# A change to a kernel

A Trainium2 kernel in Tile. Each change is traced through the code before it is run; then its result is given, and at the end why.

## The inputs

From the reference program:

~~~python
D_MODEL = 1024
BATCH = 1
SEQ = 1024
DEPTH = 1
N_M = 4
HD_M = 128
MW = N_M * HD_M
MLSTM_CHUNK = 128
CONV_W = 5
N_A = 4
HD_A = 64
AW = N_A * 2 * HD_A
D_MIX = MW + AW
Q_BLOCK = 128
REL_BUCKETS = 32
REL_MAX_DIST = 128
D_FF = 4 * D_MODEL
EPS = 1e-6
C_QK_M = 0
C_V_M = 2 * MW
C_O_M = 3 * MW
C_G = 4 * MW
C_Q_A = C_G + 4 * N_M
C_K_A = C_Q_A + AW
C_V_A = C_K_A + AW
D_IN = C_V_A + AW
kernel_name = 'hybrid_mlstm_diffattn_block'
_drawn_inputs = setup_inputs
def setup_inputs(seed: int = 0) -> dict:
    key = jax.random.key(seed)
    ks = jax.random.split(key, 20)
    f32 = jnp.float32
    nrm = lambda k, s, sc: jax.random.normal(k, s, f32) * sc
    forget_base = jnp.array([0.0, 1.0, 0.0, 1.0], f32)[:, None] * jnp.linspace(3.0, 6.0, N_M, dtype=f32)[None, :]
    return {
        'x': nrm(ks[0], (BATCH, SEQ, D_MODEL), 1.0),
        'norm1_g': 1.0 + nrm(ks[1], (DEPTH, D_MODEL), 0.02),
        'w_in': nrm(ks[2], (DEPTH, D_MODEL, D_IN), D_MODEL ** -0.5),
        'conv_w': nrm(ks[3], (DEPTH, CONV_W, 2 * MW), CONV_W ** -0.5),
        'conv_b': nrm(ks[4], (DEPTH, 2 * MW), 0.01),
        'gate_b': forget_base[None] + nrm(ks[5], (DEPTH, 4, N_M), 0.1),
        'mlstm_norm_g': 1.0 + nrm(ks[6], (DEPTH, MW), 0.02),
        'q_norm_g': 1.0 + nrm(ks[7], (DEPTH, HD_A), 0.02),
        'k_norm_g': 1.0 + nrm(ks[8], (DEPTH, HD_A), 0.02),
        'lambdas': nrm(ks[9], (DEPTH, 4, HD_A), 0.1),
        'diff_norm_g': 1.0 + nrm(ks[10], (DEPTH, AW), 0.02),
        'rel_bias': nrm(ks[11], (REL_BUCKETS, N_A), 0.5),
        'w_out': nrm(ks[12], (DEPTH, D_MIX, D_MODEL), D_MIX ** -0.5),
        'norm2_g': 1.0 + nrm(ks[13], (DEPTH, D_MODEL), 0.02),
        'w_ff1': nrm(ks[14], (DEPTH, D_MODEL, D_FF), D_MODEL ** -0.5),
        'w_ff2': nrm(ks[15], (DEPTH, D_FF, D_MODEL), D_FF ** -0.5),
    }
def setup_inputs(seed=0):
    import zlib
    import numpy as np
    out = dict(_drawn_inputs(seed))
    spreads = {}
    factors = {'conv_b': 8.0,
     'mlstm_norm_g': 7.942,
     'q_norm_g': 5.437,
     'k_norm_g': 5.831,
     'lambdas': 5.165,
     'diff_norm_g': 5.466,
     'norm2_g': 3.322}
    for name, (base, spread) in spreads.items():
        noise = np.random.default_rng([zlib.crc32(name.encode()), seed]).standard_normal(out[name].shape)
        drawn = base * np.exp(spread * noise) if base else spread * noise
        out[name] = __import__('jax').numpy.asarray(drawn.astype(out[name].dtype))
    for name, factor in factors.items():
        out[name] = (out[name] * factor).astype(out[name].dtype)
    return out
~~~

## The kernel

This version passes the check below. Parts that the changes do not touch are left out, as marked.

~~~python
# ... lines 1 to 3 stand in the diff
import concourse.tile as tile
from concourse import mybir
from concourse._compat import with_exitstack
from concourse.masks import make_identity
F32 = mybir.dt.float32
F32R = mybir.dt.float32r
AF = mybir.ActivationFunctionType
ALU = mybir.AluOpType
PSUM = bass.MemoryType.PSUM
P = 128
S = 1024
D = 1024
KT = D // P
NC = S // P
NH = 4
HB = 512
EPS = 1e-6
LAM_INIT = 0.8 - 0.6 * math.exp(-0.3 * 0)
BIG = 1e30
N_FF = 32
N_PAIR = N_FF // 2
N_FIRST = 6
NTOE = 1408
V_G1 = 0
V_CW = 8
V_CB = 48
V_MG = 56
V_DG = 60
V_G2 = 64
V_QG = 72
V_KG = 73
V_GI = 74
# ... lines 36 to 39 left out
def hybrid_block_kernel(ctx: ExitStack, tc: tile.TileContext, xT, w_v, w_kg, w_c, w_va, w_qa, w_o, w_1, w_2, vec, rel, onehot, outT):
    nc = tc.nc
    const = ctx.enter_context(tc.tile_pool(reuse_waits="tile", name="const", bufs=1))
    m_dram = tc.dram_tile([64, P], F32, name="m_dram")
    sc_dram = tc.dram_tile([64, P], F32, name="sc_dram")
    dec_dram = tc.dram_tile([64, 1], F32, name="dec_dram")
    bt_dram = tc.dram_tile([NH, 2048], F32, name="bt_dram")
    vm_dram = tc.dram_tile([NC, P, 512], F32, name="vm_dram")
    va_dram = tc.dram_tile([NC, P, 512], F32, name="va_dram")
# ... lines 49 to 51 left out
    y_dram = [[tc.dram_tile([P, HB], F32, name=f"y_dram{l}{n}") for n in range(KT)] for l in range(2)]
    x_dram = [tc.dram_tile([P, HB], F32, name=f"x_dram{c}") for c in range(N_FIRST)]
    g_dram = [[tc.dram_tile([2, P, HB], F32, name=f"g_dram{i}_{j}") for j in range(N_PAIR // 2)] for i in range(7)]
    mx_dram = [[tc.dram_tile([P, 2, HB], F32, name=f"mx_dram{h}{g}") for g in range(2)] for h in range(NH)]
    ident = const.tile([P, P], F32, name="ident")
    make_identity(nc, ident)
# ... lines 58 to 60 left out
    nc.sync.dma_start(vecs[:, 0:V_CW], vec[:, 0:V_CW])
    def vcol(i, n=1):
        return vecs[:, i : i + n]
# ... lines 64 to 72 left out
    def parameters():
        nc.vector.tensor_scalar(mg, vcol(V_MG, 4), 0.5 * math.sqrt(P), None, op0=ALU.mult)
        nc.vector.tensor_scalar(dg, vcol(V_DG, 4), math.sqrt(P) * (1.0 - LAM_INIT), None, op0=ALU.mult)
        nc.vector.tensor_scalar(g2, vcol(V_G2, 8), math.sqrt(D), None, op0=ALU.mult)
        nc.vector.tensor_scalar(nqk, vcol(V_QG), vcol(V_KG), -8.0, op0=ALU.mult, op1=ALU.mult)
        for i in range(2):
            l = vcol(V_LM + 128 * i, 64)
            nc.vector.tensor_tensor_reduce(
                l, l, vcol(V_LM + 128 * i + 64, 64), 1.0, 0.0, ALU.mult, ALU.add, lms[:, i : i + 1]
            )
        nc.scalar.activation(lms, lms, AF.Exp)
        nc.vector.tensor_tensor(nlam, lms[:, 1:2], lms[:, 0:1], op=ALU.subtract)
        nc.vector.tensor_scalar(nlam, nlam, -LAM_INIT, None, op0=ALU.add)
    decb = const.tile([P, 64], F32, name="decb")
    ucol = const.tile([P, 64], F32, name="ucol")
    wcol = const.tile([P, 64], F32, name="wcol")
    fcol = const.tile([P, 64], F32, name="fcol")
    actx = ExitStack()
    apool = actx.enter_context(tc.tile_pool(reuse_waits="tile", name="apool", bufs=1))
    hhi = [apool.tile([P, S], F32R, name=f"hhi{k}") for k in range(KT)]
    hlo = [apool.tile([P, S], F32R, name=f"hlo{k}") for k in range(KT)]
    rb = apool.tile([P, S], F32, name="rb")
    rcol = apool.tile([P, NC], F32, name="rcol")
    def split_tiles(pool, tag, bufs, raw_pool, raw_bufs, lo_eng, name, width=1024):
        raw = raw_pool.tile([P, width], F32, tag="raw", name=f"raw_{name}", bufs=raw_bufs)
        hi = pool.tile([P, width], F32R, tag=f"{tag}h", name=f"hi_{name}", bufs=bufs)
        lo = pool.tile([P, width], F32R, tag=f"{tag}l", name=f"lo_{name}", bufs=bufs)
        def load(src, at, n):
            sl = slice(at, at + n)
            nc.sync.dma_start(raw[:, sl], src[:, sl])
            with issued():
                nc.scalar.activation(hi[:, sl], raw[:, sl], AF.Copy)
            lo_eng.tensor_tensor(lo[:, sl], raw[:, sl], hi[:, sl].bitcast(F32), op=ALU.subtract)
        return hi, lo, load
    def split(pool, src, tag, raw_pool, bufs, raw_bufs, lo_eng, name):
        hi, lo, load = split_tiles(pool, tag, bufs, raw_pool, raw_bufs, lo_eng, name)
        load(src, 0, 1024)
        return hi, lo
    latest = [None]
    copied, earlier = [None], []
    def act(*args, **kw):
        copied[0] = nc.scalar.activation(*args, **kw).ins
    def issued():
        i = earlier[-4] if len(earlier) >= 4 else None
        return tc.issue_after(i) if i is not None else nullcontext()
    loaded = [None]
    def mm3(out, ahi, alo, bhi, blo, start, stop):
        nc.tensor.matmul(out, ahi, bhi, start=start, stop=False)
        nc.tensor.matmul(out, ahi, blo, start=False, stop=False)
        latest[0] = nc.tensor.matmul(out, alo, bhi, start=False, stop=stop).ins
    w2ctx, wctx = ExitStack(), ExitStack()
    wpools = [(w2ctx.enter_context(tc.tile_pool(reuse_waits="tile", name="wpool2", bufs=1)), 2)]
    wpools.append((wctx.enter_context(tc.tile_pool(reuse_waits="tile", name="wpool3", bufs=1)), 3))
    wturn = [0]
    def wstage(name, lo_eng):
# ... lines 128 to 133 stand in the diff
        return hi[:, 0:n], lo[:, 0:n]
    gctx = ExitStack()
    gp = gctx.enter_context(tc.tile_pool(reuse_waits="tile", name="gates", bufs=1, side="right"))
    kgctx = ExitStack()
    kgp = kgctx.enter_context(tc.tile_pool(reuse_waits="tile", name="kgp", bufs=1, side="right"))
    sctx = ExitStack()
    stp = sctx.enter_context(tc.tile_pool(reuse_waits="tile", name="start", bufs=2, side="right"))
    with tc.tile_pool(reuse_waits="tile", name="ps0", bufs=8, space=PSUM) as ps0:
        acc = stp.tile([P, S], F32, name="acc", bufs=1)
        pv = [ps0.tile([P, HB], F32, tag="pv", name=f"pv{t}") for t in range(NC)]
        for _ in range(12):
            nc.tensor.matmul(pv[0][:, 0:P], ones, ones, start=True, stop=True)
        for k in range(KT):
            parts = (4, 2)[k] if k < 2 else 1
            n = S // parts
            xt = stp.tile([P, S], F32, tag="xt", name=f"xt{k}", bufs=3)
            if k % 2 == 0:
                whi, wlo, wload = wstage(f"v{k}", nc.vector)
            for i in range(parts):
                sl = slice(i * n, (i + 1) * n)
                if k == 0 and i == 0:
                    wload(w_v[0], 0, HB)
                elif k > 1 and k % 2 == 0:
                    wload(w_v[k // 2], 0, 1024)
                load = nc.sync.dma_start(xt[:, sl], xT[k][:, sl])
                if k == 0 and i == parts - 1:
                    wload(w_v[0], HB, HB)
                nc.scalar.activation(hhi[k][:, sl], xt[:, sl], AF.Copy, scale=vcol(V_G1 + k))
                nc.vector.scalar_tensor_tensor(
                    hlo[k][:, sl], xt[:, sl], vcol(V_G1 + k), hhi[k][:, sl].bitcast(F32), op0=ALU.mult, op1=ALU.subtract
                )
            if k == 0:
                nc.gpsimd.tensor_tensor(acc, xt, xt, op=ALU.mult)
            else:
                sq = stp.tile([P, S], F32, tag="sq", name=f"sq{k}")
                if k < 2:
                    nc.gpsimd.tensor_tensor(sq, xt, xt, op=ALU.mult)
# ... lines 171 to 174 left out
            ops = [(hhi[k], whi), (hlo[k], whi), (hhi[k], wlo)]
            order = [(t, i) for i in range(3) for t in range(NC)] if k == 0 else [(t, i) for t in range(NC) for i in range(3)]
            for t, i in order:
                a, b = ops[i]
                nc.tensor.matmul(
                    pv[t], a[:, t * P : (t + 1) * P], b[:, o : o + HB], start=k == 0 and i == 0, stop=k == KT - 1 and i == 2
                )
            if k == 2:
                with tc.issue_after(load.ins):
                    nc.sync.dma_start(vecs[:, V_CW:], vec[:, V_CW:])
        parameters()
        vr = [stp.tile([P, S], F32, tag="xt" if i < 3 else "sq", name=f"vr{i}", bufs=3 if i < 3 else 2) for i in range(4)]
        vr = [vr[t // 2][:, (t % 2) * HB : (t % 2 + 1) * HB] for t in range(NC)]
        for t in range(NC):
            if t % 2 == 0:
                nc.scalar.activation(vr[t], pv[t], AF.Copy)
            else:
                nc.vector.tensor_copy(vr[t], pv[t])
    mctx = ExitStack()
    psM = mctx.enter_context(tc.tile_pool(reuse_waits="tile", name="psM", bufs=2, space=PSUM))
    psctxA = ExitStack()
    psA = psctxA.enter_context(tc.tile_pool(reuse_waits="tile", name="psA", bufs=2, space=PSUM))
    pending = []
    rate = [1, 1]
    def step():
        rate[1] += rate[0]
        n = int(rate[1])
        rate[1] -= n
        with tc.issue_after(latest[0]):
            while n > 0 and pending:
                try:
                    next(pending[0])
                    n -= 1
                except StopIteration:
                    pending.pop(0)
# ... lines 210 to 215 stand in the diff
        p = psA.tile([P, S], F32, tag="pj", name=f"pj_{name}")
        for half in range(2):
            sl = slice(half * HB, (half + 1) * HB)
            for k in range(KT):
                kk = slice(k * P, (k + 1) * P)
                mm3(p[:, sl], whi[:, kk], wlo[:, kk], hhi[k][:, sl], hlo[k][:, sl], k == 0, k == KT - 1)
                if k % 4 == 3:
                    step()
        return p
    def head_norm(pool, src, z, t, name):
        zt = z
        nc.scalar.activation(zt.rearrange("p (a b) -> p a b", a=src.shape[1]), src, AF.Copy, scale=rcol[:, t : t + 1])
        sq = pool.tile([P, 8, 64], F32, tag="zsq", name=f"zsq{name}{t}", bufs=2)
        nc.scalar.activation(sq.rearrange("p a b -> p (a b)"), zt, AF.Square)
        ss = pool.tile([P, 8], F32, tag="zss", name=f"zss{name}{t}", bufs=2)
        nc.vector.tensor_reduce(ss, sq, axis=mybir.AxisListType.X, op=ALU.add)
        last = nc.vector.tensor_scalar(ss, ss, 64 * EPS, None, op0=ALU.add)
        rsqrt(ss, ss, 8)
        with tc.issue_after(last.ins):
            norm_end()
        z8 = zt.rearrange("p (a b) -> p a b", b=64)
        ends.append(lambda: nc.vector.tensor_tensor(z8, z8, ss[:, :, None].to_broadcast([P, 8, 64]), op=ALU.mult))
    ends = []
    def norm_end():
        if ends:
            ends.pop()()
    def head_turn(pool, tag, bufs, z, g, is_q):
        dst = q_dram if is_q else k_dram
        yield
        if is_q or g == 1:
            yield
        for h in range(NH):
            p = psM.tile([P, HB], F32, tag="sA", name=f"pz{is_q}{g}{h}")
            for t in range(4):
                nc.tensor.transpose(p[:, t * P : (t + 1) * P], z[:, t, h * P : (h + 1) * P], ident)
            zz = pool.tile([P, 2, HB], F32, tag=tag, name=f"zz{is_q}{g}{h}", bufs=bufs).bitcast(F32R)
            if is_q:
                pr = p.rearrange("p (b t) -> p b t", t=P)[:, :, ::-1]
                zv = zz.rearrange("p i (b t) -> p i b t", t=P)
                act(zv[:, 0], pr, AF.Copy, scale=nqk)
                nc.vector.scalar_tensor_tensor(
                    zv[:, 1], pr, nqk, zv[:, 0].bitcast(F32), op0=ALU.mult, op1=ALU.subtract
                )
            else:
                act(zz[:, 0], p, AF.Copy)
                nc.vector.tensor_tensor(zz[:, 1], p, zz[:, 0].bitcast(F32), op=ALU.subtract)
            for m in range(2):
                nc.scalar.dma_start(
                    dst[h][g][:, m] if is_q else dst[h][g][:, :, m, :].rearrange("i p t -> p i t"),
                    zz[m * 64 : m * 64 + 64].bitcast(F32),
                )
            yield
            if bufs == 2:
                yield
    def distance_bias():
# ... lines 271 to 274 left out
        nc.scalar.activation(rts[:, 0], rt, AF.Copy)
        nc.vector.tensor_tensor(rts[:, 1], rt, rts[:, 0].bitcast(F32), op=ALU.subtract)
        yield
        for i in range(4):
            sl = slice(i * HB, (i + 1) * HB)
            oh = kgp.tile([32, HB], F32R, tag="oh", name=f"oh{i}", bufs=3)
            nc.gpsimd.dma_start(oh, onehot[:, sl])
            bt = kgp.tile([NH, HB], F32, tag="bt", name=f"bt{i}", bufs=2)
            pb = psM.tile([P, HB], F32, tag="sA", name=f"pbt{i}")
            for j in range(2):
                nc.tensor.matmul(pb[0:32, :], rts[:, j], oh, start=j == 0, stop=j == 1)
            nc.scalar.activation(bt, pb[0:NH, :], AF.Copy)
            nc.scalar.dma_start(bt_dram[:, sl], bt)
            yield
    def first_norms():
        pc = psM.tile([P, HB], F32, tag="sA", name="prc")
        for t in range(NC):
# ... lines 292 to 301 left out
    z1 = gp.tile([P, 4, HB], F32, name="z1")
    zs = [kgp.tile([P, 4, HB], F32, tag="z", name=f"z{i}", bufs=2) for i in range(2)]
    pkg = {}
    for t in range(NC):
        if t < NC - 1:
            ts = (t,) if t < NC - 2 else (t, t + 1)
            for a in ts:
                pkg[a] = psA.tile([P, 2, HB], F32, tag="pj", name=f"pkg{a}")
            for n, (k, a, j) in enumerate((k, a, j) for k in range(KT) for a in ts for j in range(2)):
                tt = slice(a * P, (a + 1) * P)
                hi, lo = wkg[k // 2]
# ... lines 313 to 325 left out
                pb = psM.tile([P, HB], F32, tag="sA", name=f"prb{i}")
# ... lines 327 to 334 left out
    def gates():
        pt = psM.tile([P, HB], F32, tag="sA", name="pgt")
# ... lines 337 to 344 left out
        nc.scalar.activation(w, w, AF.Exp, scale=-1.0)
# ... lines 346 to 363 left out
        for rows, st in dirs:
            nc.vector.tensor_tensor_scan(b[rows, ::st], ft[rows, ::st], zero[rows, ::st], 0.0, op0=ALU.add, op1=ALU.add)
        nc.vector.tensor_tensor(u, it, b, op=ALU.subtract)
        for rows, st in dirs:
# ... lines 368 to 371 left out
        for (rows, _), at in zip(dirs, (P - 1, 0)):
# ... lines 373 to 377 left out
        pe = psM.tile([P, HB], F32, tag="sA", name="pe")
        for i in range(2):
            nc.tensor.matmul(pe[0:1, i * 64 : i * 64 + 64], tails[:, i : i + 1], ident[0:64, 0:64], start=True, stop=True)
            nc.gpsimd.memset(er[i], BIG if i == 0 else -BIG)
# ... lines 382 to 397 left out
        yield
        yield
        pm = psM.tile([P, HB], F32, tag="sA", name="pm")
# ... lines 401 to 405 left out
        nc.sync.dma_start(m_dram, mt)
        sc = w
        nc.scalar.activation(sc, mt, AF.Exp, bias=mp, scale=-1.0)
        nc.sync.dma_start(sc_dram, sc)
        nml = gp.tile([64, 1], F32, name="nml")
        for (rows, _), at in zip(dirs, (P - 1, 0)):
            nc.vector.tensor_scalar(nml[rows, :], mt[rows, at : at + 1], -1.0, None, op0=ALU.mult)
        dec = gp.tile([64, 1], F32, name="dec")
        nc.scalar.activation(dec, mp, AF.Exp, bias=nml)
        nc.sync.dma_start(dec_dram, dec)
        ws = u1
        nc.scalar.activation(ws, u, AF.Exp, bias=nml)
        fl = b
        nc.vector.tensor_tensor(fl, b, mt, op=ALU.add)
        nc.scalar.activation(fl, fl, AF.Exp, bias=lnk[0:64, :], scale=-1.0)
        yield
        pt = psM.tile([P, HB], F32, tag="sA", name="pt")
        for i, (src, dst) in enumerate(((u, ucol), (ws, wcol), (fl, fcol))):
            nc.tensor.transpose(pt[:, i * 64 : i * 64 + 64], src, ident[0:64, 0:64])
            nc.vector.tensor_copy(dst, pt[:, i * 64 : i * 64 + 64])
        nc.sync.dma_start(decb, bass.AP(tensor=dec_dram.tensor, offset=dec_dram.offset, ap=[[0, P], [1, 64]]))
    def row_block(src, name, lo_eng, done):
        w = [wsplit(src[i], f"{name}{i}", lo_eng) for i in range(4)]
        for tp in range(NC // 2):
            p = psA.tile([P, S], F32, tag="pj", name=f"p{name}{tp}")
            last = tp == NC // 2 - 1
            order = [(j, k) for k in range(KT) for j in range(2)] if last else [(j, k) for j in range(2) for k in range(KT)]
            for n, (j, k) in enumerate(order):
                t = 2 * tp + j
                tt = slice(t * P, (t + 1) * P)
                o = (k % 2) * HB
                mm3(
                    p[:, j * HB : (j + 1) * HB], hhi[k][:, tt], hlo[k][:, tt],
                    w[k // 2][0][:, o : o + HB], w[k // 2][1][:, o : o + HB], k == 0, k == KT - 1,
                )
                if n % 4 == 3:
                    step()
            for j in range(2):
                done(2 * tp + j, p[:, j * HB : (j + 1) * HB])
    norm_end()
    pending.append(head_turn(kgp, "zz", 3, zs[1], 1, False))
    pending.append(gates())
    zs.append(kgp.tile([P, 4, HB], F32, tag="z", name="z2", bufs=2))
    def qa_done(t, p):
        head_norm(kgp, p[:, None, :], (zs[2] if t < 4 else z1)[:, t % 4], t, "q")
        if t == 4:
            pending.append(distance_bias())
            pending.append(head_turn(kgp, "zz", 3, zs[2], 0, True))
# ... lines 454 to 574 stand in the diff
            flv = fcol.rearrange("p (d r) -> p r d", d=2)[:, h * 8 + 4 * g : h * 8 + 4 * g + 4, :]
# ... lines 576 to 615 stand in the diff
    mctx.close()
    wctx.close()
    wpools.pop()
    bctx = ExitStack()
    tpool = bctx.enter_context(tc.tile_pool(reuse_waits="tile", name="tpool", bufs=1, side="right"))
    mix = [[None] * KT for _ in range(2)]
    mix[0][NH:] = [tpool.tile([P, 2, HB], F32R, name=f"mix0{NH + h}") for h in range(NH)]
    spctx = ExitStack()
    spool = spctx.enter_context(tc.tile_pool(reuse_waits="tile", name="spool", bufs=1))
    psctx = ExitStack()
    psB = psctx.enter_context(tc.tile_pool(reuse_waits="tile", name="psB", bufs=1, space=PSUM))
    for tag, bufs in (("pl", 2), ("pav", 1), ("pw", 1)):
        psB.tile([P, S if tag == "pl" else HB], F32, tag=tag, name=f"{tag}_first", bufs=bufs)
    def output_gates():
        for h in range(NH):
            whi, wlo = wsplit(w_c[8 + h], f"o{h}", nc.vector if h < 2 else nc.gpsimd)
            for g in range(2):
                sl = slice(g * HB, (g + 1) * HB)
                p = psB.tile([P, HB], F32, tag="pw", name=f"po{h}{g}")
                for k in range(KT):
                    kt = slice(k * P, (k + 1) * P)
                    mm3(p, whi[:, kt], wlo[:, kt], hhi[k][:, sl], hlo[k][:, sl], k == 0, k == KT - 1)
                    if k == 3:
                        yield
                mf = spool.tile([P, HB], F32, tag="mf", name=f"mfo{h}{g}")
                loaded[0] = nc.sync.dma_start(mf, mf_dram[h][g]).ins
                so = spool.tile([P, HB], F32, tag="so", name=f"so{h}{g}")
                nc.vector.tensor_tensor(so, p, rb[:, sl], op=ALU.mult)
                nc.scalar.activation(so, so, AF.Tanh, scale=0.5)
                nc.vector.scalar_tensor_tensor(so, so, 1.0, mf, op0=ALU.add, op1=ALU.mult)
                mm = spool.tile([P, 2, HB], F32R, tag="mm", name=f"mm{h}{g}")
                nc.scalar.activation(mm[:, 0], so, AF.Copy)
                nc.gpsimd.tensor_tensor(mm[:, 1], so, mm[:, 0].bitcast(F32), op=ALU.subtract)
                nc.gpsimd.dma_start(mx_dram[h][g], mm.bitcast(F32))
                yield
    class Item:
        pass
    items = []
    for half in range(2):
        for h in range(NH):
            head = Item()
            for qi in range(4):
                it = Item()
                it.h, it.half, it.qi, it.qb, it.head = h, half, qi, 4 * half + qi, head
                items.append(it)
    def att_load(it):
        h, half, hd = it.h, it.half, it.head
# ... lines 663 to 665 left out
        hd.kk = tpool.tile([P, 2, S], F32R, tag="kk", name=f"kk{half}{h}", bufs=2)
        for g in range(2):
            nc.gpsimd.dma_start(
                hd.kk[:, :, g * HB : (g + 1) * HB], k_dram[h][g].rearrange("i p m t -> (i p) m t")
            )
        hd.toe = tpool.tile([P, NTOE], F32, tag="toe", name=f"toe{half}{h}", bufs=2)
        first = h * 2048 + 128 * (4 - 4 * half)
        nc.sync.dma_start(hd.toe, bass.AP(tensor=bt_dram.tensor, offset=bt_dram.offset + first, ap=[[1, P], [1, NTOE]]))
        hd.v = tpool.tile([P, NC, P], F32, tag="v", name=f"v{half}{h}", bufs=2)
        nc.sync.dma_start(hd.v, va_dram[:, :, h * P : (h + 1) * P].rearrange("c p v -> p c v"))
    def att_logits(it):
# ... lines 677 to 679 left out
        for m in range(2):
            pl = psB.tile([P, S], F32, tag="pl", name=f"pl{qb}{h}{m}", bufs=2)
            for i in range(2):
                for kh in range(2):
                    sl = slice(kh * HB, (kh + 1) * HB)
                    nc.tensor.matmul(
                        pl[:, sl], hd.q[:, m, i, qi * P : (qi + 1) * P], hd.kk[:, m, sl], start=i == 0, stop=i == 1
                    )
            lt = tpool.tile([P, S], F32, tag=f"l{m}", name=f"l{qb}{h}{m}", bufs=3)
# ... lines 689 to 694 left out
    def att_weights(it):
# ... lines 696 to 702 left out
        for j2 in range(2):
# ... lines 704 to 706 left out
            at = tpool.tile([P, HB], F32, tag="at", name=f"at{qb}{h}{j2}", bufs=4)
# ... lines 708 to 712 left out
    def att_product(it):
# ... lines 714 to 716 left out
        for c in range(NC):
            at = it.ats[c // 4][:, (c % 4) * P : (c % 4 + 1) * P]
            nc.tensor.matmul(pav[:, 0:P], at, it.head.v[:, c], start=c == 0, stop=c == NC - 1)
        it.on = tpool.tile([P, P], F32, tag="on", name=f"on{qb}{h}", bufs=6)
# ... lines 721 to 726 left out
        h, half = items[0].h, items[0].half
# ... lines 728 to 741 left out
    def out_product(half, psum):
        sl = slice(half * HB, (half + 1) * HB)
        acc[half] = opool.tile([P, HB], F32, tag="yacc", name=f"yacc{half}")
        order = (0, 1, 2, 3, 4, 5, 6, 7) if half == 0 else (4, 5, 6, 0, 1, 2, 3, 7)
        ps, ws = {}, {}
        def load(n):
            if n < KT:
                ws[n] = split(opool, w_o[n], "wo", opool, 3, 2, nc.gpsimd if half == 0 else nc.vector, f"wo{half}{n}")
        def part(n, first, end):
# ... lines 751 to 758 left out
            for j in range(first, end):
                k = order[j]
                kt = slice(k * P, (k + 1) * P)
# ... lines 762 to 806 left out
    rate[0] = 1
    for _ in range(5):
        step()
    rate[0] = 0.8
    for n in range(35):
# ... lines 812 to 820 left out
        if n == 14:
            drain()
# ... lines 823 to 825 left out
            ypool = ctx.enter_context(tc.tile_pool(reuse_waits="tile", name="ypool", bufs=1))
# ... lines 827 to 829 left out
            opool = cctx.enter_context(tc.tile_pool(reuse_waits="tile", name="opool", bufs=1))
# ... lines 831 to 840 left out
    drain()
# ... lines 842 to 851 left out
    mpool2 = mctx2.enter_context(tc.tile_pool(reuse_waits="tile", name="mpool2", bufs=1, side="right"))
    y1pool = mctx2.enter_context(tc.tile_pool(reuse_waits="tile", name="y1pool", bufs=1, side="right"))
    xctx = ExitStack()
    xpool = xctx.enter_context(tc.tile_pool(reuse_waits="tile", name="xpool", bufs=1, side="right"))
    yq.append([y1pool.tile([P, 2, HB], F32, tag=f"y1_{j}", name=f"y1_{j}") for j in range(KT // 2)])
# ... lines 857 to 859 left out
    def cut_hi(dst, src, idx=slice(None)):
        nc.scalar.activation(dst[0][idx], src, AF.Copy)
    def cut_lo(dst, src, idx=slice(None)):
        nc.vector.tensor_tensor(dst[1][idx], src, dst[0][idx].bitcast(F32), op=ALU.subtract)
# ... lines 864 to 893 left out
    psF = ctx.enter_context(tc.tile_pool(reuse_waits="tile", name="psF", bufs=1, space=PSUM))
    norms = row_norms(0)
    next(norms)
    for n, _ in enumerate(work):
# ... lines 898 to 909 left out
    x2pool = fctx.enter_context(tc.tile_pool(reuse_waits="tile", name="x2pool", bufs=1))
    xf |= {i: parts(x2pool, f"x{i}", [P, 4, HB]) for i in (3, 6, 5, 7, 4)}
    order = ctx.enter_context(ExitStack())
    order.enter_context(tc.manual_schedule())
    table = []
    def when(t, f, *args):
        table.append((t, len(table), f, args))
    bank = {}
    def product(p, wf, wi, i, start, stop):
        for k in range(4):
            kt = slice(k * P, (k + 1) * P)
            wh, wl = (x[wi][:, kt] for x in wf)
# ... lines 922 to 932 left out
    at = lambda i: (slice(None), i)
# ... lines 934 to 950 left out
    for c in range(N_PAIR):
        begin[c] = t
        last = (1, 6, 2, 5, 7, 3, 4)
# ... lines 954 to 959 left out
    sub, add = ALU.subtract, ALU.add
    def mlp_tile(tag, c, bufs=1):
        return mpool2.tile([P, HB], F32, tag=tag, name=f"{tag}_{c}", bufs=bufs)
    def store(i, c, src, eng=nc.sync):
        eng.dma_start(g_dram[i - 1][c // 2][c % 2], src)
    def relu2(t, src=None, to=None):
# ... lines 966 to 1132 left out
    def open_za():
        xctx.close()
        zpools["a"] = mctx2.enter_context(tc.tile_pool(reuse_waits="tile", name="zapool", bufs=1, side="right"))
    def open_z():
        fctx.close()
        zpools["z"] = ctx.enter_context(tc.tile_pool(reuse_waits="tile", name="zpool", bufs=1))
    when(ends_at[2, N_PAIR - 1], open_za)
    when(T2, open_z)
    def z_tile(name, tag, bufs=1, pool="z"):
# ... lines 1142 to 1176 left out
    def z_step(s):
# ... lines 1178 to 1185 left out
        for b, n in loop:
            p = banks[x + n]
            nn = slice(n * P, (n + 1) * P)
            wh, wl = (t[:, b, nn] for t in z_part(s)[0])
# ... lines 1190 to 1260 left out
    for _, _, f, args in sorted(table, key=lambda x: x[:2]):
        f(*args)
    mctx2.close()
def _onehot():
    import numpy as np
    first = [1, 2, 3, 4, 5, 6, 7, 8, 12, 16, 23, 32, 46, 64, 91]
# ... lines 1267 to 1272 left out
def kernel(x, norm1_g, w_in, conv_w, conv_b, gate_b, mlstm_norm_g, q_norm_g, k_norm_g, lambdas,
# ... lines 1274 to 1305 left out
        "w_c": ctile(cols),
# ... lines 1307 to 1316 left out
    arrays, args = {}, []
    for name, a in ins.items():
        arrays[f"in_{name}_dram"] = a
        args.append(nc.dram_tensor(f"in_{name}_dram", a.shape, mybir.dt.from_np(a.dtype), kind="ExternalInput").ap())
# ... lines 1321 to 1326 left out
~~~

## The check

Each version is built for the chip and then run in the instruction-level simulator with its race detector on. The run must end, and the outputs must be finite and agree with the reference within bounds. A version can fail by a data race, a semaphore race, a deadlock, NaN or inf, wrong values, a read of memory that it has not written, or a refusal by the build. The simulator fills memory that was never written with NaN and refuses most reads of bytes that still belong to an earlier tile. Tile gives a tile its slot at its first write; tiles of one tag take their slots in the order in which the code first writes them, while other ready work may be reordered; a deadlock over slots is found when the kernel is built.

## Change 1, to the kernel above

~~~diff
--- before.py
+++ after.py
@@ -1,3 +1,4 @@
+import heapq
 import math
 from contextlib import ExitStack, nullcontext
 import concourse.bass as bass
@@ -128,6 +129,13 @@
         pool, bufs = wpools[0 if len(wpools) == 1 or wturn[0] % 5 < 2 else 1]
         wturn[0] += 1
         return split_tiles(pool, "w", bufs, wpools[0][0], 2, lo_eng, name, 1056)
+    def w_tiles(name):
+        pool, bufs = wpools[0 if len(wpools) == 1 or wturn[0] % 5 < 2 else 1]
+        wturn[0] += 1
+        raw = wpools[0][0].tile([P, 1056], F32, tag="raw", name=f"raw_{name}", bufs=2)
+        hi = pool.tile([P, 1056], F32R, tag="wh", name=f"hi_{name}", bufs=bufs)
+        lo = pool.tile([P, 1056], F32R, tag="wl", name=f"lo_{name}", bufs=bufs)
+        return hi, lo, raw
     def wsplit(src, name, lo_eng=None, n=1024):
         hi, lo, load = wstage(name, lo_eng or nc.gpsimd)
         load(src, 0, n)
@@ -210,6 +218,15 @@
     def drain():
         while pending:
             step()
+    clock, table, made = [0.0], [], []
+    def when(t, f, *args):
+        heapq.heappush(table, (t, len(made), f, args))
+        made.append(t)
+    def tick():
+        clock[0] += 1
+        while table and table[0][0] < clock[0]:
+            _, _, f, args = heapq.heappop(table)
+            f(*args)
     def proj(src, name):
         earlier.append(copied[0])
         whi, wlo = wsplit(src, name)
@@ -454,121 +471,178 @@
     row_block(w_qa, "qa", nc.vector, qa_done)
     norm_end()
     pj0 = proj(w_c[0], "c0")
+    ahead = {n: wsplit(w_c[c], f"c{c}") for n, c in ((1, 4), (2, 1))}
     drain()
     kgctx.close()
     mpctx = ExitStack()
     mpool = mpctx.enter_context(tc.tile_pool(reuse_waits="tile", name="mpool", bufs=1, side="right"))
-    pending.append(head_turn(mpool, "qs", 2, z1, 1, True))
     pad = mpool.tile([P, S + 4], F32, name="pad")
     nc.gpsimd.memset(pad[:, 0:2], 0.0)
     nc.gpsimd.memset(pad[:, S + 2 : S + 4], 0.0)
-    def conv(c, tag):
-        p = pj0 if c == 0 else proj(w_c[c], f"c{c}")
-        xp = pad
-        nc.vector.tensor_tensor(xp[:, 2 : S + 2], p, rb, op=ALU.mult)
-        y = mpool.tile([P, S], F32, tag=tag, name=f"{tag}{c}", bufs=2)
-        cw = V_CW + 5 * c
-        nc.scalar.activation(y, xp[:, 0:S], AF.Identity, bias=vcol(V_CB + c), scale=vcol(cw))
+    E = mybir.EngineType
+    order = ExitStack()
+    order.enter_context(tc.manual_schedule(engines={E.PE, E.DVE, E.Activation, E.Pool}))
+    O = dict(
+        Q1=0.3, Q2=0.9, Q3=1.5, Q4=2.1, QS=3.1,
+        K1=0.3, K2=0.9, K3=1.5, K4=2.1, KS=3.1,
+        VA=-6.0, EL=-2.0, A0=0.5, A1=1.5, X0=2.0, X1=3.0, X2=4.0, X3=5.0,
+        P0=6.2, P1=7.2, D0=8.3, D1=9.3, D2=10.3, D3=11.3, D4=12.3, D5=13.3, D6=14.3, D7=15.3, B0=16.4, B1=17.4,
+        S0=8.8, S1=10.8, U0=9.6, U1=11.6,
+        T0=17.6, T1=18.3, T2=19.0, T3=19.7, T4=20.4, T5=21.1, T6=21.8, T7=22.5,
+        N0=20.0, N1=22.8, R0=21.5, R1=24.3, F0=23.0, F1=25.8, M0=25.0, M1=27.8, W0=-12.0, W1=-8.0, W2=-6.5, V0=-6.0, WV=4.0,
+        Z0=1.5, Z1=3.0, Z2=4.5, Z3=6.0,
+    )
+    fill = [4, 1, 5, 2, 6, 3, 7, 8, 9, 10, 11]
+    O.update(globals().get("_OVR", {}))
+    fill = O.pop("fill", fill)
+    begin_at = {x: 8 * n for n, x in enumerate(fill)}
+    end_at = {x: t + 8 for x, t in begin_at.items()}
+    end_at[0] = 0
+    W, PJ = {}, {0: pj0}
+    need = []
+    for x in fill:
+        if x < 8:
+            need.append((begin_at[x], x))
+        elif not any(y >= 8 for _, y in need):
+            need += [(begin_at[x], y) for y in range(8, 12)]
+    W[4], W[1] = ahead[1], ahead[2]
+    def w_room(x):
+        W[x] = w_tiles(f"w{x}")
+        nc.sync.dma_start(W[x][2][:, 0:1024], w_c[x] if x < 8 else w_va[x - 8])
+    def w_hi(x):
+        hi, _, raw = W[x]
+        act(hi[:, 0:1024], raw[:, 0:1024], AF.Copy)
+    def w_lo(x):
+        hi, lo, raw = W[x]
+        nc.gpsimd.tensor_tensor(lo[:, 0:1024], raw[:, 0:1024], hi[:, 0:1024].bitcast(F32), op=ALU.subtract)
+    late = 0
+    for t, x in need:
+        if x in W:
+            continue
+        late = max(t + (O["V0"] + (x - 8) * O["WV"] if x >= 8 else 0), late)
+        when(late + O["W0"], w_room, x)
+        when(late + O["W1"], w_hi, x)
+        when(late + O["W2"], w_lo, x)
+    def conv(h, x, at, pre):
+        tag = "q" if x < 4 else "k"
+        y = {}
+        cw = V_CW + 5 * x
+        def first():
+            y[0] = mpool.tile([P, S], F32, tag=tag, name=f"{tag}{x}", bufs=2)
+            nc.vector.tensor_tensor(pad[:, 2 : S + 2], PJ[x], rb, op=ALU.mult)
+            act(y[0], pad[:, 0:S], AF.Identity, bias=vcol(V_CB + x), scale=vcol(cw))
+        def tap(j):
+            nc.vector.scalar_tensor_tensor(y[0], pad[:, j : j + S], vcol(cw + j), y[0], op0=ALU.mult, op1=ALU.add)
+        def silu():
+            act(y[0], y[0], AF.Silu)
+        when(at, first)
         for j in range(1, 5):
-            nc.vector.scalar_tensor_tensor(y, xp[:, j : j + S], vcol(cw + j), y, op0=ALU.mult, op1=ALU.add)
-        nc.scalar.activation(y, y, AF.Silu)
+            when(at + O[f"{pre}{j}"], tap, j)
+        when(at + O[f"{pre}S"], silu)
         return y
-    turns = []
-    def mlstm(h, q, k):
-        va = mpool.tile([P, NC, 129], F32, tag="va", name=f"va{h}", bufs=2)
-        nc.gpsimd.memset(va[:, :, 128:129], 1.0)
-        nc.sync.dma_start(va[:, :, 0:128], vm_dram[:, :, h * P : (h + 1) * P].rearrange("c p v -> p c v"))
-        st = mpool.tile([P, NC, 2, 129], F32, tag="st", name=f"st{h}")
+    def mlstm(h, q, k, at):
+        V = {}
         idx = lambda d, c: d * 32 + h * 8 + c
-        kts = []
-        for g in range(2):
+        def piece(name, f, *args):
+            when(at + O[name], f, *args)
+        def values():
+            V["va"] = va = mpool.tile([P, NC, 129], F32, tag="va", name=f"va{h}", bufs=2)
+            nc.gpsimd.memset(va[:, :, 128:129], 1.0)
+            nc.sync.dma_start(va[:, :, 0:128], vm_dram[:, :, h * P : (h + 1) * P].rearrange("c p v -> p c v"))
+        def load():
+            for g in range(2):
+                V["e", g] = mpool.tile([P, 2, HB], F32, tag="e", name=f"e{h}{g}", bufs=2)
+                V["qs", g] = mpool.tile([P, 2, HB], F32, tag="qs", name=f"qs{h}{g}", bufs=2)
+                for src, dst in ((m_dram, V["e", g]), (sc_dram, V["qs", g])):
+                    nc.sync.dma_start(
+                        dst,
+                        bass.AP(
+                            tensor=src.tensor, offset=src.offset + (h * 8 + 4 * g) * P,
+                            ap=[[0, P], [32 * P, 2], [1, HB]],
+                        ),
+                    )
+        def ev(g, d):
+            return V["e", g][:, d, :].rearrange("p (c t) -> p c t", t=P)
+        def select(g):
+            for d in range(2):
+                sg = 1 if d == 0 else -1
+                nc.gpsimd.affine_select(
+                    ev(g, d), ev(g, d), pattern=[[0, 4], [sg, P]], compare_op=ALU.is_ge, fill=BIG, base=0,
+                    channel_multiplier=-sg,
+                )
+        def exps(g, d):
+            for i in range(4):
+                j = idx(d, 4 * g + i)
+                act(ev(g, d)[:, i, :], ev(g, d)[:, i, :], AF.Exp, bias=ucol[:, j : j + 1], scale=-1.0)
+        def keys(g):
             pk = psM.tile([P, HB], F32, tag="sA", name=f"pk{h}{g}")
             for i in range(4):
                 c = 4 * g + i
-                nc.tensor.transpose(pk[:, i * P : (i + 1) * P], k[:, c * P : (c + 1) * P], ident)
-            kt = mpool.tile([P, HB], F32, tag="kt", name=f"kt{h}{g}", bufs=2)
+                nc.tensor.transpose(pk[:, i * P : (i + 1) * P], k[0][:, c * P : (c + 1) * P], ident)
+            V["kt", g] = kt = mpool.tile([P, HB], F32, tag="kt", name=f"kt{h}{g}", bufs=2)
             act(kt, pk, AF.Copy)
-            kts.append(kt)
-        yield
-        for g in range(2):
-            for i in range(4):
-                c = 4 * g + i
-                d0, d1 = (0 if c < NC - 1 else 1), (2 if c > 0 else 1)
-                wv = mpool.tile([P, 2, 129], F32, tag="wv", name=f"wv{h}{c}", bufs=4)
-                for d in range(d0, d1):
-                    nc.vector.tensor_scalar(
-                        wv[:, d, :], va[:, c, :], wcol[:, idx(d, c) : idx(d, c) + 1], 1.0, op0=ALU.mult, op1=ALU.mult
-                    )
-                pd = psM.tile([P, 2, 129], F32, tag="tot", name=f"pd{h}{c}")
-                nc.tensor.matmul(
-                    pd[:, d0:d1, :], kts[g][:, i * P : (i + 1) * P], wv[:, d0:d1, :], start=True, stop=True
+        def state(c):
+            if c == 0:
+                V["st"] = mpool.tile([P, NC, 2, 129], F32, tag="st", name=f"st{h}", bufs=2)
+            st, va = V["st"], V["va"]
+            d0, d1 = (0 if c < NC - 1 else 1), (2 if c > 0 else 1)
+            wv = mpool.tile([P, 2, 129], F32, tag="wv", name=f"wv{h}{c}", bufs=4)
+            for d in range(d0, d1):
+                nc.vector.tensor_scalar(
+                    wv[:, d, :], va[:, c, :], wcol[:, idx(d, c) : idx(d, c) + 1], 1.0, op0=ALU.mult, op1=ALU.mult
                 )
-                if c == 0:
-                    nc.vector.tensor_copy(st[:, 1, 0, :], pd[:, 0, :])
-                elif c < NC - 1:
-                    nc.vector.scalar_tensor_tensor(
-                        st[:, c + 1, 0, :], st[:, c, 0, :], decb[:, idx(0, c) : idx(0, c) + 1], pd[:, 0, :],
-                        op0=ALU.mult, op1=ALU.add,
-                    )
-                if c > 0:
-                    act(st[:, c - 1, 1, :], pd[:, 1, :], AF.Copy)
-                if i % 2 == 1 and c < NC - 1:
-                    yield
-        for c in range(NC - 2, 0, -1):
-            nc.vector.scalar_tensor_tensor(
-                st[:, c - 1, 1, :], st[:, c, 1, :], decb[:, idx(1, c) : idx(1, c) + 1], st[:, c - 1, 1, :],
-                op0=ALU.mult, op1=ALU.add,
+            pd = psM.tile([P, 2, 129], F32, tag="tot", name=f"pd{h}{c}")
+            i = c % 4
+            nc.tensor.matmul(
+                pd[:, d0:d1, :], V["kt", c // 4][:, i * P : (i + 1) * P], wv[:, d0:d1, :], start=True, stop=True
             )
-        es = []
-        for g in range(2):
-            e = mpool.tile([P, 2, HB], F32, tag="e", name=f"e{h}{g}", bufs=2)
-            qs = mpool.tile([P, 2, HB], F32, tag="qs", name=f"qs{h}{g}", bufs=2)
-            for src, dst in ((m_dram, e), (sc_dram, qs)):
-                nc.sync.dma_start(
-                    dst,
-                    bass.AP(
-                        tensor=src.tensor, offset=src.offset + (h * 8 + 4 * g) * P,
-                        ap=[[0, P], [32 * P, 2], [1, HB]],
-                    ),
+            V["pd", c] = pd
+            if c > 0:
+                act(st[:, c - 1, 1, :], pd[:, 1, :], AF.Copy)
+        def forward(c):
+            st, pd = V["st"], V.pop(("pd", c))
+            if c == 0:
+                nc.vector.tensor_copy(st[:, 1, 0, :], pd[:, 0, :])
+            elif c < NC - 1:
+                nc.vector.scalar_tensor_tensor(
+                    st[:, c + 1, 0, :], st[:, c, 0, :], decb[:, idx(0, c) : idx(0, c) + 1], pd[:, 0, :],
+                    op0=ALU.mult, op1=ALU.add,
                 )
-            for d in range(2):
-                sg = 1 if d == 0 else -1
-                ev = e[:, d, :].rearrange("p (c t) -> p c t", t=P)
-                nc.gpsimd.affine_select(
-                    ev, ev, pattern=[[0, 4], [sg, P]], compare_op=ALU.is_ge, fill=BIG, base=0, channel_multiplier=-sg
+        def backward(first):
+            st = V["st"]
+            for c in range(first, first - 3, -1):
+                nc.vector.scalar_tensor_tensor(
+                    st[:, c - 1, 1, :], st[:, c, 1, :], decb[:, idx(1, c) : idx(1, c) + 1], st[:, c - 1, 1, :],
+                    op0=ALU.mult, op1=ALU.add,
                 )
-                for i in range(4):
-                    j = idx(d, 4 * g + i)
-                    act(ev[:, i, :], ev[:, i, :], AF.Exp, bias=ucol[:, j : j + 1], scale=-1.0)
+        def scores(g):
             ps = psM.tile([P, HB], F32, tag="sA", name=f"ps{h}{g}")
             for i in range(4):
                 sl = slice((4 * g + i) * P, (4 * g + i + 1) * P)
-                nc.tensor.matmul(ps[:, i * P : (i + 1) * P], k[:, sl], q[:, sl], start=True, stop=True)
+                nc.tensor.matmul(ps[:, i * P : (i + 1) * P], k[0][:, sl], q[0][:, sl], start=True, stop=True)
+            e = V["e", g]
             nc.vector.tensor_tensor(e, ps[:, None, :].to_broadcast([P, 2, HB]), e, op=ALU.mult)
+        def scaled(g):
+            qs = V["qs", g]
             nc.vector.tensor_tensor(
-                qs, q[:, None, g * HB : (g + 1) * HB].to_broadcast([P, 2, HB]), qs, op=ALU.mult
+                qs, q[0][:, None, g * HB : (g + 1) * HB].to_broadcast([P, 2, HB]), qs, op=ALU.mult
             )
-            es.append((e, qs))
-        yield
-        if turns:
-            yield from turns.pop()
-        tos = []
-        for g in range(2):
-            e, qs = es[g]
-            to = mpool.tile([P, 4, 2, 129], F32, tag="to", name=f"to{h}{g}", bufs=2)
-            for i in range(4):
-                c = 4 * g + i
-                sl = slice(i * P, (i + 1) * P)
-                pt = psM.tile([P, 2, 129], F32, tag="tot", name=f"tot{h}{c}")
-                for d in range(2):
-                    inter = (c > 0) if d == 0 else (c < NC - 1)
-                    nc.tensor.matmul(pt[:, d, :], e[:, d, sl], va[:, c, :], start=True, stop=not inter)
-                    if inter:
-                        nc.tensor.matmul(pt[:, d, :], qs[:, d, sl], st[:, c, d, :], start=False, stop=True)
-                act(to[:, i], pt, AF.Copy)
-                if i == 1:
-                    yield
-            nd = mpool.tile([P, 16], F32, tag="nd", name=f"nd{h}{g}", bufs=2)
+        def sums(c):
+            g, i = c // 4, c % 4
+            if i == 0:
+                V["to", g] = mpool.tile([P, 4, 2, 129], F32, tag="to", name=f"to{h}{g}", bufs=2)
+            e, qs, va, st = V["e", g], V["qs", g], V["va"], V["st"]
+            sl = slice(i * P, (i + 1) * P)
+            pt = psM.tile([P, 2, 129], F32, tag="tot", name=f"tot{h}{c}")
+            for d in range(2):
+                inter = (c > 0) if d == 0 else (c < NC - 1)
+                nc.tensor.matmul(pt[:, d, :], e[:, d, sl], va[:, c, :], start=True, stop=not inter)
+                if inter:
+                    nc.tensor.matmul(pt[:, d, :], qs[:, d, sl], st[:, c, d, :], start=False, stop=True)
+            act(V["to", g][:, i], pt, AF.Copy)
+        def divide(g):
+            to = V["to", g]
+            V["nd", g] = nd = mpool.tile([P, 16], F32, tag="nd", name=f"nd{h}{g}", bufs=2)
             n2 = nd[:, 0:8].rearrange("p (c d) -> p c d", d=2)
             den = to[:, :, :, 128]
             nc.vector.scalar_tensor_tensor(n2, den, -1.0, den, op0=ALU.mult, op1=ALU.max)
@@ -576,40 +650,96 @@
             nc.vector.tensor_tensor(n2, n2, flv, op=ALU.max)
             nc.vector.reciprocal(nd[:, 0:8], nd[:, 0:8])
             hf, hb = to[:, :, 0, 0:128], to[:, :, 1, 0:128]
+            nc.gpsimd.tensor_tensor(hb, hb, n2[:, :, 1:2].to_broadcast([P, 4, P]), op=ALU.mult)
             nc.vector.tensor_tensor(hf, hf, n2[:, :, 0:1].to_broadcast([P, 4, P]), op=ALU.mult)
-            nc.gpsimd.tensor_tensor(hb, hb, n2[:, :, 1:2].to_broadcast([P, 4, P]), op=ALU.mult)
+        def squares(g):
+            to, nd = V["to", g], V["nd", g]
+            hf, hb = to[:, :, 0, 0:128], to[:, :, 1, 0:128]
             nc.vector.tensor_tensor(hf, hf, hb, op=ALU.add)
             for i in range(4):
                 act(to[:, i, 1, 0:128], to[:, i, 0, 0:128], AF.Square, accum_out=nd[:, 8 + i : 9 + i])
+        def unit(g):
+            to, nd = V["to", g], V["nd", g]
+            hf = to[:, :, 0, 0:128]
             nc.vector.tensor_scalar(nd[:, 12:16], nd[:, 8:12], P * EPS, None, op0=ALU.add)
             rsqrt(nd[:, 12:16], nd[:, 12:16], 4)
             nc.gpsimd.tensor_tensor(hf, hf, nd[:, 12:16][:, :, None].to_broadcast([P, 4, P]), op=ALU.mult)
-            tos.append(to)
-            yield
-        turns.append(mlstm_turn(h, tos))
-    def mlstm_turn(h, tos):
-        for g in range(2):
-            to = tos[g]
+        def turned(g):
+            to = V["to", g]
             po = psM.tile([P, HB], F32, tag="sA", name=f"po{h}{g}")
             for i in range(4):
                 nc.tensor.transpose(po[:, i * P : (i + 1) * P], to[:, i, 0, 0:128], ident)
-            mf = mpool.tile([P, HB], F32, tag="kt", name=f"mf{h}{g}", bufs=2)
+            mf = mpool.tile([P, HB], F32, tag="mf", name=f"mf{h}{g}", bufs=2)
             act(mf, po, AF.Copy, scale=mg[:, h : h + 1])
             nc.scalar.dma_start(mf_dram[h][g], mf)
-            yield
-    rate[0] = 2
+        piece("VA", values)
+        piece("EL", load)
+        for g in range(2):
+            piece(f"A{g}", select, g)
+            for d in range(2):
+                piece(f"X{2 * g + d}", exps, g, d)
+            piece(f"P{g}", keys, g)
+        for c in range(NC):
+            piece(f"D{c}", state, c)
+            when(at + O[f"D{c}"] + O.get("DF", 0.0), forward, c)
+        piece("B0", backward, NC - 2)
+        piece("B1", backward, NC - 5)
+        for g in range(2):
+            piece(f"S{g}", scores, g)
+            piece(f"U{g}", scaled, g)
+        for c in range(NC):
+            piece(f"T{c}", sums, c)
+        for g in range(2):
+            piece(f"N{g}", divide, g)
+            piece(f"R{g}", squares, g)
+            piece(f"F{g}", unit, g)
+            piece(f"M{g}", turned, g)
+    z1_turn = head_turn(mpool, "qs", 2, z1, 1, True)
+    for n in range(4):
+        when(O[f"Z{n}"], lambda first: [next(z1_turn, None) for _ in range(4 if first else 2)], n == 0)
     for h in range(NH):
-        q = conv(h, "q")
-        k = conv(4 + h, "k")
-        pending.append(mlstm(h, q, k))
+        q = conv(h, h, end_at[h], "Q")
+        k = conv(h, 4 + h, end_at[4 + h], "K")
+        mlstm(h, q, k, end_at[4 + h])
     def va_done(t, p):
         vt = z1[:, t % 4]
         nc.scalar.activation(vt, p, AF.Copy, scale=rcol[:, t : t + 1])
         nc.scalar.dma_start(va_dram[t], vt)
-    row_block(w_va, "va", nc.gpsimd, va_done)
-    drain()
-    pending.append(turns.pop())
-    drain()
+    def rows(tp):
+        p = psA.tile([P, S], F32, tag="pj", name=f"pva{tp}")
+        last = tp == NC // 2 - 1
+        turn = [(j, k) for k in range(KT) for j in range(2)] if last else [(j, k) for j in range(2) for k in range(KT)]
+        for n, (j, k) in enumerate(turn):
+            t = 2 * tp + j
+            tt = slice(t * P, (t + 1) * P)
+            o = (k % 2) * HB
+            w = W[8 + k // 2]
+            mm3(
+                p[:, j * HB : (j + 1) * HB], hhi[k][:, tt], hlo[k][:, tt],
+                w[0][:, o : o + HB], w[1][:, o : o + HB], k == 0, k == KT - 1,
+            )
+            if n % 2 == 1:
+                tick()
+        for j in range(2):
+            va_done(2 * tp + j, p[:, j * HB : (j + 1) * HB])
+    def columns(x):
+        PJ[x] = p = psA.tile([P, S], F32, tag="pj", name=f"pj_c{x}")
+        for half in range(2):
+            sl = slice(half * HB, (half + 1) * HB)
+            for k in range(KT):
+                kk = slice(k * P, (k + 1) * P)
+                mm3(p[:, sl], W[x][0][:, kk], W[x][1][:, kk], hhi[k][:, sl], hlo[k][:, sl], k == 0, k == KT - 1)
+                if k % 2 == 1:
+                    tick()
+    table_at = clock[0] = -0.5
+    for x in fill:
+        if x < 8:
+            columns(x)
+        else:
+            rows(x - 8)
+    while table:
+        tick()
+    order.close()
     mpctx.close()
     gctx.close()
     psctxA.close()
~~~

### Trace

1. The diff, hunk by hunk.
 - Imports `heapq`.
 - Adds `w_tiles`: tags "raw", "wh", "wl", 1056 columns, the same tags and widths as `split_tiles`.
 - Adds `clock`, `table`, `when` and `tick`, a heap sorted by (time, push number).
 - Adds `ahead` (w_c[4], w_c[1]) before `drain()`. A `manual_schedule` now covers PE, DVE, Activation and Pool, and offsets `O` replace the generators.
 - `conv` is cut into timed pieces over `pad`, "q", "k" and `PJ`.
 - `mlstm` is cut into timed pieces. "st" goes from the pool's bufs=1 to bufs=2, and the transposed output moves from "kt" to a new tag "mf" with bufs=2.
 - z1's head turn is timed. `rows` and `columns` drive the clock, and the table is emptied at the end.

2. Clock arithmetic. `begin_at` is 4:0, 1:8, 5:16, 2:24, 6:32, 3:40, 7:48, 8:56, and so on. `columns` ticks at odd k, which is 4 per half and 8 in all. `rows` ticks at odd n of 16, also 8. The clock starts at -0.5. Heads start at `end_at[4+h]` = 8, 24, 40, 56. The clock and the table agree.

3. Weights. `need` is 4, 1, 5, 2, 6, 3, 7 and then 8..11 at 56. W[4] is `ahead[1]` = w_c[4] and W[1] is `ahead[2]` = w_c[1], so the names match. For x=5, room falls at 16-12=4, hi at 8 and lo at 9.5, all before columns(5) at 16. The raw tile is filled on sync, read by Activation, then read by Pool against hi. Producers come before use.

4. Accumulator slots. pj has two slots of two banks. PJ[0] is read by conv 0 at time 0, and columns(1) starts near 7.5. PJ[4] is read at 8, and columns(5) starts near 15.5. psM has "sA" and "tot" with two one-bank slots each, so 4+4 = 8 banks. This closes.

5. conv tiles. "q" is written at 0, 16, 32, 48. q0 is last read at 8+11.6 = 19.6, before its slot returns at 32. "k" is written at 8, 24, 40, 56, and k4 is last read at 18.8. `pad` is rewritten every 8 units and its last tap is at +2.1. These close. `head_turn` yields twice, then does head 0, so 4 `next` calls and then 2 each finish the four heads by Z3=6.0. `load` of head 0 is also at 6.0 but is pushed later, so the "qs" order is right.

6. Are two slots of "e" enough between heads? Head 0 loads e00 and e01 at 8-2 = 6. Head 1 loads e10 and e11 at 24-2 = 22. e00 is still read by `sums(3)` of head 0 at 8+19.7 = 27.7, and e01 by `sums(7)` at 30.5. So the DMA into e10 has to wait for PE's sums(3).
 - Pool's `select(0)` of head 1 at 24.5 waits for that DMA.
 - Activation's `exps(0,0)` of head 1 at 26.0 waits for `select`.
 - Activation's copy of `sums(1)`, head 0, is at 8+18.3 = 26.3, behind those exps in code order.
 - PE's sums(3) takes the "tot" slot of sums(1), which that copy frees.
 - If the listed engines keep code order, this is a closed cycle: e10 waits for sums(3), sums(3) for copy(1), copy(1) for exps, and exps for e10.
 This is a real deadlock over slots, also found at build time.

7. The other mlstm tags. va is written at 2, 18, 34, 50, and va0 is last read at 30.5, before 34. "to" of head 0 starts at 25.6 and ends at 35.8, and head 1 starts at 41.6. st0 is last read at 30.5 and st1 starts at 32.3. "kt" and "mf" also have room. Only "e" and "qs" overlap.

8. Is there space for the second "st" and for "mf"? The change adds 8256 + 4096 = 12352 bytes per partition. Pools open together are added up.
 - mpool: pad 4112; q 8192; k 8192; va 2*4128 = 8256; st 2*8256 = 16512; kt 4096; wv 4*1032 = 4128; e 8192; qs 8192; to 2*4128 = 8256; nd 2*64 = 128; mf 4096. Sum 82352.
 - apool, still read as `hhi` and `hlo`: 16*4096 + 4096 + 32 = 69664.
 - wpool2 and wpool3: raw 2*4224 = 8448, hi and lo 2*2*4224 = 16896, then 2*3*4224 = 25344. Sum 50688.
 - gates pool: z1 is 4*512*4 = 8192, and it stays open for `va_done`.
 - const: ident 512 and decb, ucol, wcol, fcol at 256 each. Sum 1536.
 The sum is 82352 + 69664 + 50688 + 8192 + 1536 = 212432.

9. The limit. The Trainium skill's SBUF page gives 224 KiB active less 16 KiB of descriptor scratch, about 208 KiB, which is 212992 bytes. That leaves 560. `vecs` is declared in left-out lines, but `vcol(V_LM + 128 * i + 64, 64)` with i=1 reads up to column V_LM+256. Columns through V_GI=74 are in use as well, so if V_LM follows them the tile holds at least 331 fp32 columns, 1324 bytes. Even V_LM=0 would need 1024. The sum becomes 213756, over by 764. The gate tiles (mt, b, w, ft, it, about 512 bytes each), `ones`, mg, dg and g2 come on top.

10. Does the same sum refuse the passing version? Without the 12352 bytes it stands at 201404 plus the gate tiles, a few KiB, below 212992. kgp is closed before mpool opens and the start pool is closed too, so nothing else in the sum is double-counted. The passing kernel therefore fits and this one does not. Left-out lines could change the scratch size, but nothing printed does.

11. Operands. The `sums`, `divide`, `squares` and `unit` operands are those of the old body. Pool takes `affine_select`, multiplies and subtracts on SBUF only, and DMA touches no PSUM. These hold.

12. Weighing. Two faults appear at build. The pools exceed the partition by printed sizes, and this is independent of any schedule. The slot cycle on "e" needs Activation held to code order, and it sits well after mpool is opened and placed. The space fault is met first. If the real limit is larger, the deadlock over "e" is the next forecast. A pass would need both to be absent.

Verdict before the run: the build refuses it (chance of passing: 7 in 100).

### Result

The version deadlocked.

~~~text
DeadlockException: Deadlock detected!
Tile e10_2026 (needed by I-2028, InstDMACopy from kernel.py::557) is waiting for a slot of tag 'e' of pool 'mpool' (bufs=2); all of that tag's slots are held by e00_1792, e01_1796.
Tile qs10_2027 (needed by I-2029, InstDMACopy from kernel.py::557) is waiting for a slot of tag 'qs' of pool 'mpool' (bufs=2); all of that tag's slots are held by qs00_1793, qs01_1797.
Tile va2_2294 (needed by I-2296, InstDMACopy from kernel.py::551) is waiting for a slot of tag 'va' of pool 'mpool' (bufs=2); all of that tag's slots are held by va0_1729, va1_1958.
Tile raw_w7_2340 (needed by I-2343, InstDMACopy from kernel.py::511) is waiting for a slot of tag 'raw' of pool 'wpool2' (bufs=2); all of that tag's slots are held by raw_w3_2143, raw_w6_1996.
Tile tot03_2137 (needed by I-2138, InstMatmult from kernel.py::639) is waiting for a slot of tag 'tot' of pool 'psM' (bufs=2); all of that tag's slots are held by tot01_2108, tot02_2120.
If the tiles on a line above must be live at the same time, raise bufs= for their tag or give some of them another tag.
  line 1452, in kernel: with tile.TileContext(nc) as tc:
~~~

## Trying a fix

Step 6 found it: e10 waits for e00, whose reader behind tot03 waits for Activation's tot01 copy, queued after head 1's exps. Heads start 16 apart, so A0=0.5 and A1=1.5 precede T3-16=3.7 and T7-16=6.5. Selects and exps must follow those reads.

~~~diff
--- before.py
+++ after.py
@@ -486,5 +486,5 @@
         Q1=0.3, Q2=0.9, Q3=1.5, Q4=2.1, QS=3.1,
         K1=0.3, K2=0.9, K3=1.5, K4=2.1, KS=3.1,
-        VA=-6.0, EL=-2.0, A0=0.5, A1=1.5, X0=2.0, X1=3.0, X2=4.0, X3=5.0,
+        VA=-6.0, EL=-2.0, A0=4.0, A1=7.0, X0=5.0, X1=6.0, X2=8.0, X3=9.0,
         P0=6.2, P1=7.2, D0=8.3, D1=9.3, D2=10.3, D3=11.3, D4=12.3, D5=13.3, D6=14.3, D7=15.3, B0=16.4, B1=17.4,
         S0=8.8, S1=10.8, U0=9.6, U1=11.6,
~~~

Head 1 now selects at 28 and 31, after head 0's reads at 27.7 and 30.5. Exps still precede S0=8.8 and S1=10.8. The qs users at 33.6 and 35.6 are later than the same reads, and the va, raw, tot, st and weight slots also close forward in time. No bytes are added. The remaining risk is another fault behind the deadlock. Chance of passing: 80 in 100.

The patched version passed the check.

The pass confirms that moving the selects and exps cures the cycle; the patched version was not run on a chip. It gives up their early start and leaves `EL` alone. "Selects and exps must follow those reads" is false: the exps need only stand behind the tot copies that `sums(3)` and `sums(7)` need, at 26.3 and 29.1. Raising `bufs` of "e" and "qs" is untested and costlier in space.

## Why change 1 failed

The rule is the message's slot rule, joined to the code order that `manual_schedule` gives PE, DVE, Activation and Pool. Under that order, a tile waiting for a slot is harmless only while the work that frees at least one of that tag's slots is not queued behind that tile's users.

Before the change there was no such order, and `mlstm` was a generator in the `pending` list. One head ran through all its sums before the next head's generator reached its loads, so each load stood behind the last reads of the slots it reused.

On a chip. The build stops while the instructions are being ordered, so no program exists and nothing reaches a chip.

The trace in hindsight. Step 6 found the cycle. Step 12 then ranked it second: "The space fault is met first." That rested on steps 8 to 10.

The byte sums recount correctly (82352; 212432; 213756 with the inferred `vecs`). What went unchecked is the ceiling: the Trainium skill's SBUF page says "≈208 KiB", and step 9 treated 212992 as exact. Step 9 took an overrun of 764 bytes, with the gate tiles on top, as certain, although some tiles stand in lines not shown and the page gives the limit only approximately. Step 10's "this one does not" is false: the patched version keeps `bufs=2` for "st" and the new "mf", so it has the same sum and builds. Which term or limit is off, no run shows. Step 12's "Two faults appear at build" and "The pools exceed the partition by printed sizes" are false for the same reason, and the overrun also rested on an inferred size of `vecs`.

Step 6's remaining condition could have been settled before the run: `tc.manual_schedule(engines={E.PE, E.DVE, E.Activation, E.Pool})` names every compute engine in the cycle, and `EL`, `X0`, `T1` and `T3` give the times.

To carry over. When generators are replaced by a timed table under `manual_schedule`, compare the time of each tag's next first write with the last read of the slot it reuses, then look for work on the new tile queued ahead of what that read needs on each ordered engine. Do not rank a small overrun, summed from partly printed tiles against an approximate SBUF limit, above a cycle that closes in printed numbers.
